# A change to a kernel

A Trainium2 kernel in raw Bass. Each change is traced through the code before it is run; then its result is given, and at the end why.

## The inputs

From the reference program:

~~~python
D_MODEL = 1024
BATCH = 1
SEQ = 512
DEPTH = 1
MEM_LEN = 256
EPS = 1e-6
SSD_HEADS = 16
SSD_HEAD_DIM = 64
SSD_WIDTH = SSD_HEADS * SSD_HEAD_DIM
SSD_GROUPS = 4
SSD_STATE = 128
CONV_WIDTH = 4
SSD_CHUNK = 128
CONV_CH = SSD_WIDTH + 2 * SSD_GROUPS * SSD_STATE
DA_HEADS = 8
DA_HEAD_DIM = 64
DA_V_DIM = 2 * DA_HEAD_DIM
DA_WIDTH = DA_HEADS * DA_V_DIM
Q_BLOCK = 128
NUM_BUCKETS = 32
MAX_DISTANCE = 128
IN_SIZES = (SSD_WIDTH, CONV_CH, SSD_HEADS, DA_WIDTH, DA_WIDTH, DA_WIDTH)
IN_WIDTH = SSD_WIDTH + CONV_CH + SSD_HEADS + 3 * DA_WIDTH
MIX_WIDTH = SSD_WIDTH + DA_WIDTH
CROSS_HEADS = 4
CROSS_HEAD_DIM = D_MODEL // CROSS_HEADS
D_FF = 2816
N_ATTN_HEADS = 8
HEAD_DIM = 64
ATTN_WIDTH = N_ATTN_HEADS * HEAD_DIM
CONV_GROUPS = 8
CONV_WIDTH_2 = 512
CONV_K = 3
D_FF_2 = 4 * D_MODEL
PLE_DIM = 256
SPLIT_SIZES = (ATTN_WIDTH, ATTN_WIDTH, ATTN_WIDTH, CONV_WIDTH_2, CONV_WIDTH_2, CONV_WIDTH_2, D_MODEL, D_MODEL)
D_IN = sum(SPLIT_SIZES)
_drawn_inputs = setup_inputs
def setup_inputs(seed=0):
    out = dict(first_inputs(seed))
    for name, value in second_inputs(seed + 1).items():
        if name != "x":
            out[name + "_2"] = value
    return out
def setup_inputs(seed=0):
    import zlib
    import numpy as np
    out = dict(_drawn_inputs(seed))
    spreads = {}
    factors = {'norm_ffn1_w': 3.701,
     'conv_b': 5.553,
     'd_skip': 5.176,
     'ssd_norm_w': 3.892,
     'subln_w': 4.89,
     'norm_cross_w': 8.0,
     'norm_mem_w': 8.0,
     'norm_ffn2_w': 6.735,
     'g_ple_2': 23.659}
    for name, (base, spread) in spreads.items():
        noise = np.random.default_rng([zlib.crc32(name.encode()), seed]).standard_normal(out[name].shape)
        drawn = base * np.exp(spread * noise) if base else spread * noise
        out[name] = __import__('jax').numpy.asarray(drawn.astype(out[name].dtype))
    for name, factor in factors.items():
        out[name] = (out[name] * factor).astype(out[name].dtype)
    return out
~~~

## The kernel

This version passes the check below. Parts that the changes do not touch are left out, as marked.

~~~python
from contextlib import ExitStack
import numpy as np
import concourse.bass as bass
from concourse import mybir
F32 = mybir.dt.float32
F32R = mybir.dt.float32r
ALU = mybir.AluOpType
ACT = mybir.ActivationFunctionType
AX_X = mybir.AxisListType.X
ds = bass.ds
P = 128
S = 512
TT = S // P
D = 1024
# ... lines 15 to 24 left out
NEG = -3.0e38
MASK = 1.0e30
SH, SHD, SG, SN = 16, 64, 4, 128
# ... lines 28 to 60 left out
HT = S // 2
# ... lines 62 to 76 left out
def build(nc, wstream, xT, memT, pT, cols_d, rows_d, wdt_d, relb_d, consts_d, onehot_d, pen_d, out):
    ctx = ExitStack()
    with ctx:
        sems = {}
        def sem(name):
            if name not in sems:
                sems[name] = ctx.enter_context(nc.semaphore(name))
            return sems[name]
        def norm_sem(step):
            return sem(f"norm_{step}")
        def norm_count(step, name, k):
# ... lines 88 to 90 left out
            more = {"root": 2, "row": 1}.get(step, 0)
            return n + k + (more if n > NORMS.index("n_fin") else 0)
        def gx_count(stage, k):
            return (OPERANDS.index(stage) + (stage == "pmlp")) * DC + k
# ... lines 95 to 98 left out
        def post_count(name, k):
            return POSTS.index(name) * 2 * DC + k
        def half_count(stage, k):
            return (SPLIT["o2"][1] if stage == "down_b" else 0) + k
        def tok(a):
            return slice(a * HT, (a + 1) * HT)
# ... lines 105 to 117 left out
        gx_hi = fixed("gx_hi", [DC, S], F32R)
        gx_lo = fixed("gx_lo", [DC, S], F32R)
# ... lines 120 to 158 left out
        def col(name, i):
            return cols[:, COLS[name] + i:COLS[name] + i + 1]
# ... lines 161 to 289 left out
        early_sq = at("early_sq", 2, [4, HT])
        def post_square(name, idx):
            a, m = divmod(idx, DC)
            return early_sq[:, idx, :] if name == "pmlp" and idx < 4 else post_sq[:, m, tok(a)]
# ... lines 294 to 304 left out
        PLE_BANK = {0: 2, 1: 3, 2: 4, 3: 5, 4: 3, 5: 4, 6: 5, 7: 0}
        PROJ_BANK = {0: 0, 1: 1, 2: 6, 3: 2, 4: 1, 5: 6, 6: 2, 7: 3}
        PLE_UNIT = {m: UNIT0["ple2a"] + n for m, n in enumerate((0, 1, 2, 3, 6, 7, 9, 10))}
        PROJ_UNIT = {j: UNIT0["ple2a"] + n for j, n in enumerate((4, 5, 8, 11))}
        ple_o = at("ple_o", 36, [DC, S])
        bank = [ctx.enter_context(nc.psum_tensor(f"bank{i}", [P, S], F32)) for i in range(8)]
        bias_r = nc.dram_tensor("bias_rows", (AH, BIAS_W + 1), F32, kind="Internal").ap()
        cum_r = nc.dram_tensor("cum_rows", (TT, SH, P), F32, kind="Internal").ap()
        bias_t = nc.dram_tensor("bias_spread", (AH, P, BIAS_W + 1), F32, kind="Internal").ap()
        unit_raw = [sem(f"unit_raw{i}") for i in range(RING)]
        unit_hi = sem("unit_hi")
        unit_lo = sem("unit_lo")
        unit_done = sem("unit_done")
        tile_free = sem("tile_free")
        def wait(eng, s, value):
            if not isinstance(value, int) or value > 0:
                eng.wait_ge(s, value)
        def blocks(eng, n, body, peel=0):
            for i in range(peel):
                body(i)
            if n - peel == 1:
                body(n - 1)
# ... lines 327 to 332 stand in the diff
            n = 2 + 6 * p + 2 * slot
            return tuple(i for i in (n, n + 1) if i < SIDE)
        VALUE_BANK = [1, 0, 1, 0]
        def values_before(n):
            return max(0, (n - 4) // 6)
        SIDE_BANK = [(n + values_before(n) + 1) % 2 for n in range(SIDE)]
        def side_before(n):
            same = [i for i in range(n) if SIDE_BANK[i] == SIDE_BANK[n]]
            return same[-1] + 1 if same else 0
        block = ctx.enter_context(nc.Block())
        @block.sync
        def _(sp):
            x_d = xT.rearrange("(m p) s -> p m s", p=P)
            for s in range(RING):
                sp.dma_start(w_raw[:, s, :], wstream[s]).then_inc(unit_raw[s], 16)
                for a, e in (((0, 1), (1, 2)), ((2, 4),), ((4, 6),), ((6, 8),))[s]:
                    sp.dma_start(x[:, a:e, :], x_d[:, a:e, :]).then_inc(sem(f"x_in{a}"), 16)
            for dst, src in ((consts[:, :], consts_d), (wdt[:, :, :], wdt_d),
                             (rows[:, :], bass.AP(rows_d.tensor, 0, [[0, P], [1, NROWS]]))):
                sp.dma_start(dst, src).then_inc(sem("setup_in"), 16)
            for dst, src in ((relb[0:32, :], relb_d), (onehot[0:32, :], onehot_d), (pen[0:AH, :], pen_d)):
                sp.dma_start(dst, src).then_inc(sem("small_in"), 16)
# ... lines 355 to 364 left out
        def _(pool):
            def split_unit(r, s, parts=4):
                pool.wait_ge(unit_hi, r * RING + (s + 1))
                for q in range(parts):
                    part = slice(q * UNIT // 4, (q + 1) * UNIT // 4)
                    ins = nc.gpsimd.tensor_tensor(w_lo[:, s, part], w_raw[:, s, part], w_hi[:, s, part].bitcast(F32),
                                                  ALU.subtract)
                ins.then_inc(unit_lo, 1)
# ... lines 373 to 376 left out
            def post_sums(name, a, e):
                for idx in range(a, e):
                    h = tok(idx // DC)
                    pool.wait_ge(sem("post_squared"), post_count(name, idx + 1))
                    if idx % DC == 0:
                        nc.gpsimd.tensor_copy(post_sum[:, h], post_square(name, idx)).then_inc(sem("post_summed"), 1)
                        continue
                    pool.wait_ge(sem("post_summed"), post_count(name, idx))
                    nc.gpsimd.tensor_tensor(post_sum[:, h], post_sum[:, h], post_square(name, idx), ALU.add)\
# ... lines 386 to 409 left out
        def _(pe):
# ... lines 411 to 460 left out
            def split_tail(stage, rhs, chunks, hooks):
# ... lines 462 to 464 left out
                for a in range(2):
                    for j in range(count):
# ... lines 467 to 473 left out
                        for k in range(chunks):
# ... lines 475 to 477 left out
                            mm = products(U % RING, k % UC, bank[n % 2][:, 0:HT], [r[:, tok(a)] for r in rhs(k)],
# ... lines 479 to 485 left out
            def group_by_halves(stage, name, hooks, second=3):
                at_block = dict(hooks)
                def part(a, k, j):
                    if k == 0 and a == j // 3:
                        pe.wait_ge(unit_lo, UNIT0[stage] + j + 1)
                    mm = products((UNIT0[stage] + j) % RING, k, bank[2 + j][:, tok(a)],
                                  [r[:, tok(a)] for r in gx(k)], k == 0, k == DC - 1)
                    if a == 1 and k == DC - 1 and j < 3:
                        mm.then_inc(unit_done, 1)
                for a in range(2):
                    for k in range(DC):
                        pe.wait_ge(sem("gx_lo_done"), gx_count(name, a * DC + k + 1))
# ... lines 498 to 505 left out
            def tail_of_group(stage, hooks):
                at_block = dict(hooks)
                def block_of(i):
                    for j in range(4):
                        T = TILE0[stage] + i * 4 + j
                        if first(i):
                            if j < 3:
                                continue
# ... lines 514 to 518 left out
                        dst = bank[5][:, tok(0)] if first(i) else bank[j][:, :]
                        for k in range(DC):
                            mm = products((UNIT0[stage] + j) % RING, k, dst,
                                          [r[:, tok(0)] for r in gx(k)] if first(i) else gx(k), k == 0, k == DC - 1)
# ... lines 523 to 526 left out
            def half_norm(name, summed, a):
# ... lines 528 to 533 left out
                def row():
                    pe.wait_ge(norm_sem("col"), norm_count("col", f"{name}{a}", 1))
# ... lines 536 to 538 left out
                    mm.then_inc(norm_sem("row"), 1)
                return stat, row
# ... lines 541 to 562 left out
            def norm_hooks(name, summed, stats=1, together=1):
                def stat():
                    if name == NORMS[0]:
                        pe.wait_ge(sem("setup_in"), 16 * 3)
                    if summed in POSTS:
                        pe.wait_ge(sem("post_summed"), post_count(summed, 2 * DC))
# ... lines 569 to 578 left out
                def row():
                    pe.wait_ge(norm_sem("col"), norm_count("col", name, 1))
# ... lines 581 to 583 left out
                    mm.then_inc(norm_sem("row"), 1)
                    if stats == 2:
# ... lines 586 to 588 left out
                        mm.then_inc(norm_sem("row"), 1)
                return (((together - 1, UC - 1), stat), ((together, 3), row))
            gx = lambda k: (gx_hi[:, k, :], gx_lo[:, k, :])
            def gx_ready(name):
                return lambda k: pe.wait_ge(sem("gx_lo_done"), gx_count(name, k + 1))
# ... lines 594 to 598 left out
            def opening_group():
                def high(j, k):
# ... lines 601 to 603 left out
                    nc.tensor.matmul(bank[j][:, :], w, gx_hi[:, k, :], start=(k == 0), stop=False)
                    nc.tensor.matmul(bank[j][:, :], w, gx_lo[:, k, :], start=False, stop=False)
                def low(j, ks):
                    if ks[0] == 0:
                        pe.wait_ge(unit_lo, j + 1)
                    for k in ks:
                        mm = nc.tensor.matmul(bank[j][:, :], w_lo[:, j, k * P:(k + 1) * P], gx_hi[:, k, :],
                                              start=False, stop=(k == DC - 1))
                    return mm
                pe.wait_ge(sem("dve_chain"), 2)
# ... lines 614 to 645 left out
            for k in range(DC):
                nc.tensor.matmul(bank[6][0:SH, :], wdt_hi[:, k, :], gx_hi[:, k, :], start=(k == 0), stop=False)
                nc.tensor.matmul(bank[6][0:SH, :], wdt_hi[:, k, :], gx_lo[:, k, :], start=False, stop=False)
                mm = nc.tensor.matmul(bank[6][0:SH, :], wdt_lo[:, k, :], gx_hi[:, k, :], start=False,
# ... lines 650 to 677 left out
            for g in range(2):
                token_group("z", g, (gx_hi, gx_lo), TT, 4 * g, order_of=Z_BANKS[g], between=between_z,
                            freed=(0, 2, 3, 4) if g else None)
            def ssd_front(n):
                t, g, b = n // SG, n % SG, n % 2
                tok = slice(t * P, (t + 1) * P)
# ... lines 684 to 687 left out
                nc.tensor.matmul(bank[1][:, 0:P], bc[:, g, tok], bc[:, SG + g, tok], start=True, stop=True)
                nc.tensor.transpose(bank[2 + b][:, 0:P], bc[:, g, tok], ident).then_inc(sem("cell_a"), 1)
# ... lines 690 to 745 left out
            token_group("v", 0, (gx_hi, gx_lo), TT, 8, between=turn_y)
            pe.wait_ge(tile_free, TILE0["mix_ssd"])
            token_group("v", 1, (gx_hi, gx_lo), TT, 12, order_of=V_BANKS, between=turn_y, freed=(0, 0, 9, 10))
# ... lines 749 to 888 left out
            (_, stat), (_, row) = norm_hooks("n_cross", "mix_attn")
            one_tile("cq", 0, range(DC), gx, ready=gx_ready("mix_attn"), then={7: stat})
            one_tile("cq", 1, range(DC), gx, then={3: row})
# ... lines 892 to 943 left out
            token_group("v2", 0, (gx_hi, gx_lo), TT, 20)
# ... lines 945 to 1032 left out
            (_, stat), (_, row) = norm_hooks("n_mlp", "post")
            tail_of_group("up_a", {1: stat, 7: row})
# ... lines 1035 to 1046 left out
            (_, stat), (_, row) = norm_hooks("n_ple", "pmlp")
            pe.wait_ge(sem("p_lo"), 2)
            def gate(m, hooks=()):
# ... lines 1050 to 1055 left out
                some = tok(0) if m == 3 else slice(0, S)
# ... lines 1057 to 1079 left out
            row()
# ... lines 1081 to 1088 left out
        def _(act):
            chain = [0]
            def link(ins):
                chain[0] += 1
                ins.then_inc(sem("act_chain"), 1)
                act.wait_ge(sem("act_chain"), chain[0])
            def round_unit(v, j):
# ... lines 1096 to 1103 left out
                nc.scalar.copy(w_hi[:, j, :], w_raw[:, j, :]).then_inc(unit_hi, 1)
# ... lines 1105 to 1110 left out
            def norm(name, stats=1, width=D):
                act.wait_ge(norm_sem("stat"), norm_count("stat", name, 1))
                if stats == 1:
                    ins = nc.scalar.activation(root_col[:, 0:TT], bank[7][:, 0:TT], ACT.Sqrt, bias=eps_col[:, :],
                                               scale=1.0 / width)
                else:
                    ins = nc.scalar.activation(root_col[:, :], bank[7][:, 0:2 * TT], ACT.Copy, scale=1.0 / width)
                ins.then_inc(norm_sem("root"), 1)
            def next_operand(stage, weight, i, j, m, T, src, src_ready):
                act.wait_ge(src_ready, T)
                nc.scalar.activation(tile_of(gx_hi, m), tile_of(src, m), ACT.Copy, scale=col_at(weight, m))\
                  .then_inc(sem("gx_hi_done"), 1)
                act.wait_ge(sem("summed"), sum_count(stage, m + 1))
                nc.scalar.activation(square[:, :], tile_of(src, m), ACT.Square).then_inc(sem("squared"), 1)
            def residual_stage(stage, weight, per, body=4, peel=0, beside=None, behind=None, rounded=None):
                def block_of(i):
                    for j in range(body):
# ... lines 1128 to 1132 left out
                        next_operand(stage, weight, i, j, m, TILE0[stage] + m + 1, x, tile_free)
# ... lines 1134 to 1141 left out
            def token_evac(stage, g, dst, scale, n_tiles, func, factor, between=None, banks=(2, 3, 4, 5), order=range(TT)):
# ... lines 1143 to 1148 left out
                for t in order[:n_tiles]:
                    nc.scalar.activation(dst[:, t, g * S:(g + 1) * S], bank[banks[t]][:, :], func,
                                         scale=scale[:, t:t + 1]).then_inc(sem("token_free"), 1)
            def ffn(name, norm_name, weight, out_peel=0):
                def block_of(i):
                    for j in range(2):
# ... lines 1155 to 1166 left out
                        nc.scalar.copy(tile_of(ff_hi, c), ff_act[:, :]).then_inc(sem("ffn_act_hi"), 1)
# ... lines 1168 to 1170 left out
                residual_stage(f"{name}_out", weight, 3) if name == "ffn1" else final_residual()
            def final_residual():
                def block_of(i):
                    for j in range(4):
# ... lines 1175 to 1179 left out
                        nc.scalar.activation(square[:, :], tile_of(x, m), ACT.Square)\
                          .then_inc(sem("squared"), 1)
                        act.wait_ge(sem("xw_ready"), m + 1)
                        nc.scalar.activation(tile_of(gx_hi, m), tile_of(x, m), ACT.Copy,
                                             scale=col_at("g_pre_mix_2", m)).then_inc(sem("gx_hi_done"), 1)
                        nc.scalar.activation(square2[:, :], tile_of(x, m), ACT.Square)\
# ... lines 1186 to 1190 left out
            for m in range(DC):
                if m < 2 or m % 2 == 0:
                    act.wait_ge(sem(f"x_in{m}"), 16)
                nc.scalar.activation(gx_hi[:, m, :], x[:, m, :], ACT.Copy, scale=col("norm_ffn1_w", m))\
                  .then_inc(sem("gx_hi_done"), 1)
                if m in (1, 3):
                    round_unit(m // 2 + 1, m // 2 + 1)
            for m in range(DC):
                nc.scalar.activation(load_sq[:, m, :], x[:, m, :], ACT.Square).then_inc(sem("squared"), 1)
            act.wait_ge(sem("setup_in"), 16 * 3)
            nc.scalar.copy(wdt_hi[:, :, :], wdt[:, :, :]).then_inc(sem("wdt_hi"), 1)
# ... lines 1202 to 1223 left out
            z_factor = (norm_sem("col"), norm_count("col", "n_mix", 1))
# ... lines 1225 to 1246 left out
            for n in range(TT * SG + 2):
                if n < TT * SG:
# ... lines 1249 to 1253 left out
                    for r in range(GH):
                        h = g * GH + r
                        ins = nc.scalar.activation(seg[:, b, r, :], cum_row[b][:, r * P:(r + 1) * P], ACT.Relu,
                                                   bias=cum[:, t, h:h + 1], scale=-1.0)
                    link(ins)
                    if n + 2 < TT * SG:
                        load_row(n + 2)
                    nc.scalar.activation(decay[:, b, :, :], seg[:, b, :, :], ACT.Exp, scale=-1.0)\
# ... lines 1262 to 1264 left out
                    nc.scalar.copy(b_tok[:, b, :], bank[2 + b][:, 0:P]).then_inc(sem("b_copied"), 1)
                    wait(act, sem("cell_done"), n - 1)
                    for r in range(GH):
                        h = g * GH + r
                        skip = rows[:, ROWS["d_skip"] + h:ROWS["d_skip"] + h + 1]
                        ins = nc.scalar.activation(y_a[b][:, r, :], xs_tok[:, t, h * SHD:(h + 1) * SHD], ACT.Copy,
                                                   scale=skip)
                    ins.then_inc(sem("y_skip"), 1)
                if n > 1:
# ... lines 1274 to 1276 left out
                    nc.scalar.activation(ysq_tmp[:, :], z_tok[:, t, g * 256:(g + 1) * 256], ACT.Square,
                                         accum_out=y_sq[:, n - 2:n - 1]).then_inc(sem("y_squared"), 1)
            act.wait_ge(sem("y_squared"), TT * SG)
            nc.scalar.activation(y_root[:, :], y_sq[:, :], ACT.Sqrt, bias=eps_col[:, :], scale=1.0 / 256)\
# ... lines 1281 to 1289 left out
            v_factor = (norm_sem("col"), norm_count("col", "n_mix", 1))
            def round_y(j):
                act.wait_ge(sem("ys_turned"), j + 1)
                nc.scalar.activation(ys_hi[:, j, :], bank[7][:, :], ACT.Copy,
                                     scale=col("ssd_norm_w", j)).then_inc(sem("ys_hi"), 1)
            token_evac("v", 0, v_tok, rstd_col, TT, ACT.Copy, v_factor, between=round_y)
            token_evac("v", 1, v_tok, rstd_col, TT, ACT.Copy, v_factor, between=round_y, banks=V_BANKS,
                       order=(2, 3, 0, 1))
            def exps(h, n0, n1):
                for n in range(n0, n1):
# ... lines 1300 to 1302 left out
                    nc.scalar.activation(seg, seg, ACT.Exp, bias=amin[:, h % 2, c * 4 + i:c * 4 + i + 1], scale=-1.0,
                                         accum_out=rsum[:, h % 2, c * 4 + i:c * 4 + i + 1])\
                      .then_inc(sem("exped"), 1)
            def high(h):
                act.wait_ge(sem("o_turned"), h + 1)
                nc.scalar.activation(o_hi[:, h, :], bank[TURN_BANK[h]][:, :], ACT.Copy, scale=subln[:, :])\
                  .then_inc(sem("o_hi"), 1)
            for h in range(AH + 1):
# ... lines 1311 to 1315 left out
                if h > 0:
                    act.wait_ge(sem("turned"), h)
                    wait(act, sem("o_mm"), h - 1)
                    nc.scalar.copy(w_T[:, 0:S], bank[5][:, :]).then_inc(sem("wT_act"), 1)
# ... lines 1320 to 1331 left out
                if h > 0:
                    act.wait_ge(sem("o_copied"), h)
                    wait(act, sem("o_squared"), h - 1)
                    for t in range(TT):
                        n = (h - 1) * TT + t
                        ins = nc.scalar.activation(o_sq[:, t * P:(t + 1) * P], o_un[:, h - 1, t * P:(t + 1) * P],
                                                   ACT.Square, accum_out=o_ssq[:, n:n + 1])
                    ins.then_inc(sem("o_squared"), 1)
# ... lines 1340 to 1342 left out
            def memory_tile(m):
# ... lines 1344 to 1346 left out
                nc.scalar.activation(m_sq[:, :], m_T[:, m, :], ACT.Square).then_inc(sem("m_square"), 1)
                nc.scalar.activation(m_hi[:, m, :], m_T[:, m, :], ACT.Copy, scale=col("norm_mem_w", m))\
# ... lines 1349 to 1352 left out
            def memory_root(m):
                if m == 5:
                    act.wait_ge(sem("m_stat"), 1)
                    nc.scalar.activation(m_root[:, :], bank[6][:, 0:MT], ACT.Sqrt, bias=eps_col[:, :], scale=1.0 / D)\
# ... lines 1357 to 1366 left out
            for g in range(2):
                token_evac("cv", g, vx, m_rstd, MT, ACT.Copy, (sem("m_col"), 1), banks=CV_BANKS[g])
# ... lines 1369 to 1372 left out
            for n in range(XH * TT + 4):
                if n < XH * TT:
                    act.wait_ge(sem("x_min"), n + 1)
                    wait(act, sem("x_turned"), n - 3)
                    nc.scalar.activation(px[:, n % 4, :], bank[2 + n % 2][:, 0:ML], ACT.Exp,
                                         bias=xmin[:, n:n + 1], scale=-1.0, accum_out=xsum[:, n:n + 1])\
                      .then_inc(sem("x_exp"), 1)
                if n > 3 and (n - 4) % TT == TT - 1:
                    for e in range(2):
                        c = 2 * ((n - 4) // TT) + e
                        act.wait_ge(sem("ox_mm"), c + 1)
                        nc.scalar.copy(ox_hi[:, c, :], bank[7 - 3 * e][:, :]).then_inc(sem("ox_hi"), 1)
# ... lines 1385 to 1396 left out
            token_evac("v2", 0, v2_tok, rstd_col, TT, ACT.Copy, (norm_sem("col"), norm_count("col", "n_fin", 1)))
            def side(n):
                ahead("conv2", 0, SIDE, n)
                if n % 3 == 0 and 0 < n <= 12:
                    c = n // 3 - 1
                    act.wait_ge(sem("cv_out"), c + 1)
                    nc.scalar.copy(cv_hi[:, c, :], cacc[:, :]).then_inc(sem("cv_hi"), 1)
            side(0)
            side(1)
            nc.scalar.copy(stick_r[:, 0:2, :], consts[:, 4 * P:6 * P].rearrange("p (a b) -> p a b", a=2))\
              .then_inc(sem("stick_r"), 1)
            for p in range(KP + 1):
# ... lines 1409 to 1418 left out
                if p > 0:
                    act.wait_ge(sem("o2_mm"), 2 * p)
                    nc.scalar.copy(o2_hi[:, p - 1, :], bank[VALUE_BANK[p - 1]][:, :]).then_inc(sem("o2_hi"), 1)
                if p < KP:
                    for h in (2 * p, 2 * p + 1):
                        act.wait_ge(sem("sp_masked"), h + 1)
                        wait(act, sem("o2_mm"), h - 1)
                        nc.scalar.copy(sp_hi[h % 2][:, :], sp_buf[h % 2][:, :]).then_inc(sem("sp_hi"), 1)
# ... lines 1427 to 1430 left out
                if p < KP:
                    for h in (2 * p, 2 * p + 1):
                        act.wait_ge(sem("c_mm"), h + 1)
                        for bk in range(3):
                            n = S if bk < 2 else 2 * P
                            ins = nc.scalar.activation(w_buf[h % 2][:, bk * S:bk * S + n],
                                                       bank[2 + 3 * (h % 2) + bk][:, 0:n], ACT.Exp)
                        ins.then_inc(sem("w_exp"), 1)
                for n in side_tiles(p, 2)[1:]:
                    side(n)
            for c in range(8):
                for g in (c, c + 8):
                    act.wait_ge(tile_free, TILE0["gates2"] + g + 1)
                    nc.scalar.activation(gates[:, g, :], gates[:, g, :], ACT.Sigmoid,
                                         bias=col("b_gate_2", g)).then_inc(sem("gate_sig"), 1)
            with act.Fori(0, 2) as i:
                for j in range(4):
                    ahead("branch2", i, 4, j)
                    c = i * 4 + j
                    act.wait_ge(sem("mixed"), c + 1)
                    nc.scalar.copy(tile_of(gx_hi, c), br_m[:, :]).then_inc(sem("gx_hi_done"), 1)
            def whole_square(stage, name, src, m):
                act.wait_ge(tile_free, TILE0[stage] + m + 1)
                act.wait_ge(sem("summed"), sum_count(name, m + 1))
                nc.scalar.activation(square[:, :], tile_of(src, m), ACT.Square).then_inc(sem("squared"), 1)
            def half_square(stage, name, src, a, j):
                start, count, per = SPLIT[stage]
                if a == 0:
                    act.wait_ge(sem("half_free"), half_count(stage, j + 1))
                else:
                    act.wait_ge(tile_free, TILE0[stage] + start + j + 1)
                act.wait_ge(sem("summed"), sum_count(name, start + a * count + j + 1))
                nc.scalar.activation(square[:, 0:HT], src[:, start + j, tok(a)], ACT.Square)\
                  .then_inc(sem("squared"), 1)
            def half_root(name, a):
                act.wait_ge(norm_sem("stat"), norm_count("stat", f"{name}{a}", 1))
                nc.scalar.activation(root_col[:, 2 * a:2 * a + 2], bank[7 - a][:, 0:2], ACT.Sqrt, bias=eps_col[:, :],
                                     scale=1.0 / D).then_inc(norm_sem("root"), 1)
            def half_evict(j):
                m = SPLIT["o2"][0] + j
                act.wait_ge(unit_done, UNIT0["o2"] + m + 1)
                nc.scalar.copy(y_o2[:, m, tok(1)], bank[(SPLIT["o2"][1] + j) % 2][:, 0:HT]).then_inc(tile_free, 1)
                half_square("o2", "o2", y_o2, 1, j)
# ... lines 1474 to 1481 stand in the diff
                    act.wait_ge(unit_done, UNIT0["ple2a"])
                nc.scalar.activation(post_square(name, idx), x[:, m, tok(a)], ACT.Square)\
                  .then_inc(sem("post_squared"), 1)
            def post(name, weight, idxs):
                for idx in idxs:
                    post_high(name, weight, idx)
                    post_squared(name, idx)
            for m in range(4):
                ahead("o2", 0, 4, m)
                whole_square("o2", "o2", y_o2, m)
            ahead("o2", 0, 4, 4)
            for j in range(4):
                half_square("o2", "o2", y_o2, 0, j)
            half_root("n_post", 0)
            ahead("o2", 0, 4, 5)
            half_square("o2", "o2", y_o2, 1, 0)
            post_high("post", "g_pre_mlp_2", 0)
            ahead("o2", 0, 4, 6)
            half_evict(1)
            post_high("post", "g_pre_mlp_2", 1)
            post_squared("post", 0)
            ahead("o2", 0, 4, 7)
            half_evict(2)
            post_high("post", "g_pre_mlp_2", 2)
            post_squared("post", 1)
# ... lines 1507 to 1510 left out
            post_squared("post", 2)
            post_high("post", "g_pre_mlp_2", 5)
            half_root("n_post", 1)
            post_squared("post", 3)
            post_high("post", "g_pre_mlp_2", 6)
            post_squared("post", 4)
            post_squared("post", 5)
            post_high("post", "g_pre_mlp_2", 7)
            post_squared("post", 6)
            post_squared("post", 7)
            for idx in range(8, 16):
                post_high("post", "g_pre_mlp_2", idx)
                post_squared("post", idx)
            for uu in (1, 2, 3):
                ahead("up_a", 0, 4, uu)
            def up_stage(stage, half):
                def block_of(i):
                    for j in range(4):
# ... lines 1529 to 1534 left out
                        nc.scalar.copy(tile_of(up_hi, c), up_a[:, :]).then_inc(sem("up_hi"), 1)
# ... lines 1536 to 1543 left out
            for k in range(2):
                nc.scalar.copy(p_hi[:, k, :], p_T[:, k, :]).then_inc(sem("p_hi"), 1)
# ... lines 1546 to 1558 left out
            post_squared("pmlp", 0)
            post_squared("pmlp", 1)
# ... lines 1561 to 1579 left out
        def _(dve):
            chain = [0]
            def link(ins):
                chain[0] += 1
                ins.then_inc(sem("dve_chain"), 1)
                dve.wait_ge(sem("dve_chain"), chain[0])
# ... lines 1586 to 1588 left out
            def norm_column(name):
                dve.wait_ge(norm_sem("root"), norm_count("root", name, 1))
                nc.vector.reciprocal(rstd_col[:, :], root_col[:, 0:TT]).then_inc(norm_sem("col"), 1)
            def norm_row(name):
                dve.wait_ge(norm_sem("row"), norm_count("row", name, 1))
# ... lines 1594 to 1597 left out
            def add_square(stage, m):
                dve.wait_ge(sem("squared"), square_count(stage, m + 1))
                dve.wait_ge(sem("summed"), sum_count(stage, m + 1))
                nc.vector.tensor_tensor(sumsq[:, :], sumsq[:, :], square[:, :], ALU.add).then_inc(sem("summed"), 1)
            def add_square2(m):
                dve.wait_ge(sem("squared2"), m + 1)
                dve.wait_ge(sem("summed2"), m + 1)
                nc.vector.tensor_tensor(sumsq2[:, :], sumsq2[:, :], square2[:, :], ALU.add)\
                  .then_inc(sem("summed2"), 1)
            def split_lo(stage, weight, m, src):
                dve.wait_ge(sem("gx_hi_done"), gx_count(stage, m + 1))
                nc.vector.scalar_tensor_tensor(out=tile_of(gx_lo, m), in0=tile_of(src, m),
                                               scalar=col_at(weight, m), in1=tile_of(gx_hi, m).bitcast(F32),
                                               op0=ALU.mult, op1=ALU.subtract).then_inc(sem("gx_lo_done"), 1)
            def residual_stage(stage, weight, per, alpha, norm_name, body=4, peel=0, beside=None, behind=None, banks=2, shift=0):
                start_sums()
                def block_of(i):
                    for j in range(body):
                        m = i * body + j
                        dve.wait_ge(unit_done, UNIT0[stage] + m * per + per)
                        nc.vector.scalar_tensor_tensor(out=tile_of(x, m), in0=bank[(j + shift) % banks][:, :],
                                                       scalar=alpha, in1=tile_of(x, m), op0=ALU.mult, op1=ALU.add)\
# ... lines 1620 to 1622 left out
                        split_lo(stage, weight, m, x)
# ... lines 1624 to 1627 left out
            def scaled_tiles(stage, dst, count, scale=None, body=4, row=None, first=0, banks=2):
                def block_of(i):
                    for j in range(body):
                        c = i * body + j
                        dve.wait_ge(unit_done, UNIT0[stage] + first + c + 1)
                        src = bank[j % banks][:, 0:(row or rstd_row).shape[1]]
                        r = (row or rstd_row)[:, :]
                        if scale is None:
                            ins = nc.vector.tensor_tensor(tile_of(dst, c), src, r, ALU.mult)
                        else:
                            ins = nc.vector.scalar_tensor_tensor(out=tile_of(dst, c), in0=src, scalar=scale, in1=r,
                                                                 op0=ALU.mult, op1=ALU.mult)
                        ins.then_inc(tile_free, 1)
                blocks(dve, count // body, block_of)
            def ffn(name, norm_name, weight):
# ... lines 1643 to 1665 left out
                if name == "ffn1":
                    residual_stage("ffn1_out", weight, 3, 0.5, "n_mix")
# ... lines 1668 to 1670 left out
                def out_block(i):
                    for j in range(4):
# ... lines 1673 to 1675 left out
                        nc.vector.scalar_tensor_tensor(out=xm, in0=bank[j % 2][:, :], scalar=0.5, in1=xm,
                                                       op0=ALU.mult, op1=ALU.add).then_inc(tile_free, 1)
# ... lines 1678 to 1697 left out
            for m in range(DC):
                dve.wait_ge(sem("squared"), square_count("load", m + 1))
                dve.wait_ge(sem("summed"), sum_count("load", m + 1))
                nc.vector.tensor_tensor(sumsq[:, :], sumsq[:, :], load_sq[:, m, :], ALU.add).then_inc(sem("summed"), 1)
# ... lines 1702 to 1714 left out
            def conv_block(i):
                for j in range(4):
# ... lines 1717 to 1725 left out
                    nc.vector.tensor_scalar(conv_acc[:, :], conv_in[:, 0:S], col_at("conv_w", c),
                                            col_at("conv_b", c), ALU.mult, ALU.add).then_inc(sem("xbc_conv"), 1)
                    for k in range(1, 4):
                        dve.wait_ge(sem("xbc_conv"), c * 4 + k)
                        nc.vector.scalar_tensor_tensor(out=conv_acc[:, :], in0=conv_in[:, k:k + S],
                                                       scalar=col_at("conv_w", c + 16 * k), in1=conv_acc[:, :],
                                                       op0=ALU.mult, op1=ALU.add).then_inc(sem("xbc_conv"), 1)
# ... lines 1733 to 1738 left out
            for t in range(TT):
                ins = nc.vector.scalar_tensor_tensor(out=dt_pre[:, t, :], in0=bank[6][:, t * SH:(t + 1) * SH],
                                                     scalar=rstd_col[:, t:t + 1], in1=bias,
                                                     op0=ALU.mult, op1=ALU.add)
            link(ins)
# ... lines 1744 to 1799 left out
            def ssd_back(n):
# ... lines 1801 to 1806 left out
                nc.vector.tensor_tensor(y_b[:, :, :], r4(bank[4 + b][:, 0:256]), y_a[b][:, :, :], ALU.add)\
                  .then_inc(sem("y_step"), 1)
                if t > 0:
# ... lines 1810 to 1812 left out
                    nc.vector.tensor_tensor(y_b[:, :, :], y_b[:, :, :], y_c[:, :, :], ALU.add)\
# ... lines 1814 to 1816 left out
                    nc.vector.tensor_tensor(state[:, g, :, :], r4(bank[6 + b][:, 0:256]), state[:, g, :, :],
                                            ALU.add)
# ... lines 1819 to 1840 left out
            for j in range(DC):
                dve.wait_ge(sem("ys_hi"), j + 1)
                nc.vector.scalar_tensor_tensor(out=ys_lo[:, j, :], in0=bank[7][:, :],
                                               scalar=col("ssd_norm_w", j), in1=ys_hi[:, j, :].bitcast(F32),
# ... lines 1845 to 1847 left out
            def lambda_dots():
                for n, (a, b) in enumerate((("lambda_q1", "lambda_k1"), ("lambda_q2", "lambda_k2"))):
                    nc.vector.tensor_tensor_reduce(lam_tmp[:, :], r(a), r(b), 1.0, 0.0, ALU.mult, ALU.add,
                                                   lam[:, n:n + 1]).then_inc(sem("lam_dots"), 1)
                    dve.wait_ge(sem("lam_dots"), n + 1)
                link(nc.vector.tensor_scalar(subln[:, :], col("subln_w", 0), 1.0 - LAMBDA_INIT, None, ALU.mult))
            def lambda_value():
                dve.wait_ge(sem("lam_exp"), 1)
                link(nc.vector.tensor_tensor(lam[:, 4:5], lam[:, 3:4], lam[:, 2:3], ALU.subtract))
                link(nc.vector.tensor_scalar(lam[:, 5:6], lam[:, 4:5], -LAMBDA_INIT, None, ALU.add))
            def variance(h):
                dve.wait_ge(sem("o_squared"), h + 1)
                nc.vector.scalar_tensor_tensor(out=o_root[:, h * TT:(h + 1) * TT],
                                               in0=o_ssq[:, h * TT:(h + 1) * TT], scalar=1.0 / AV,
                                               in1=o_eps[:, h * TT:(h + 1) * TT], op0=ALU.mult, op1=ALU.add)\
# ... lines 1863 to 1883 left out
            def combine(h, beside=None):
# ... lines 1885 to 1891 left out
                for i in range(TT):
# ... lines 1893 to 1896 left out
                    ins = nc.vector.scalar_tensor_tensor(out=p0, in0=p1, scalar=ratio[:, b, i:i + 1], in1=p0,
                                                         op0=ALU.mult, op1=ALU.add)
                ins.then_inc(sem("diffed"), 1)
            def biased(h, n):
# ... lines 1901 to 1903 left out
                nc.vector.tensor_tensor_reduce(
                    prob[:, h % 2, c, P * (i * (i + 1) // 2):P * ((i + 1) * (i + 2) // 2)],
                    score_at(h, i, c), bias_h[h % 2][:, S - w:S], 1.0, -NEG, ALU.add, ALU.min,
                    amin[:, h % 2, c * 4 + i:c * 4 + i + 1]).then_inc(sem("score_read"), 1)
            for h in range(AH):
# ... lines 1909 to 1928 left out
                nc.vector.tensor_tensor(x[:, h, :], bank[1][:, :], x[:, h, :], ALU.add).then_inc(tile_free, 1)
# ... lines 1930 to 1944 left out
            def memory_tile(m):
                dve.wait_ge(sem("m_square"), m + 1)
                dve.wait_ge(sem("m_sum"), m + 1)
                nc.vector.tensor_tensor(m_sum[:, :], m_sum[:, :], m_sq[:, :], ALU.add).then_inc(sem("m_sum"), 1)
                dve.wait_ge(sem("m_hi"), m + 1)
                nc.vector.scalar_tensor_tensor(out=m_lo[:, m, :], in0=m_T[:, m, :], scalar=col("norm_mem_w", m),
# ... lines 1951 to 1965 left out
            scaled_tiles("ck", kx_T, 8, row=m_row, banks=CK_BANKS)
# ... lines 1967 to 1997 left out
            link(nc.vector.tensor_scalar(fin[:, 8:12], root_col[:, 0:4], EPS, None, ALU.add))
# ... lines 1999 to 2004 left out
            nc.vector.tensor_tensor(rstd_col[:, :], fin[:, 24:28], fin[:, 28:32], ALU.mult)\
              .then_inc(norm_sem("col"), 1)
            dve.wait_ge(norm_sem("row"), norm_count("row", "n_fin", 1))
            nc.vector.tensor_copy(rstd_row[:, :], bank[7][:, :]).then_inc(norm_sem("ready"), 1)
            dve.wait_ge(norm_sem("row"), norm_count("row", "n_fin", 2))
# ... lines 2010 to 2020 left out
            def side(n):
# ... lines 2022 to 2034 left out
                if n % 3 == 1:
                    dve.wait_ge(tile_free, TILE0["conv2"] + n + 1)
                    link(nc.vector.tensor_tensor(cprod[:, 2:2 + S], cc_t[:, :], cu_t[:, :], ALU.mult))
                    link(nc.vector.tensor_scalar(cacc[:, :], cprod[:, 0:S], col("w_conv_2", c), None, ALU.mult))
                    for k in (1, 2):
                        link(nc.vector.scalar_tensor_tensor(out=cacc[:, :], in0=cprod[:, k:k + S],
                                                            scalar=col("w_conv_2", 4 * k + c), in1=cacc[:, :],
                                                            op0=ALU.mult, op1=ALU.add))
# ... lines 2043 to 2053 left out
            for p in range(KP + 1):
# ... lines 2055 to 2063 left out
                for h in pair:
# ... lines 2065 to 2080 left out
                    for j in (3, 2):
                        v = at_j(j, 0)[:, 0:P]
                        ins = nc.vector.tensor_tensor(v, v, tri_lt, ALU.mult)
                    link(ins)
                    nc.vector.tensor_tensor(at_j(2, 1), at_j(2, 1), at_j(3, 0), ALU.add)
                    for j in (1, 0):
                        v = at_j(j, 0)[:, 0:P]
                        ins = nc.vector.tensor_tensor(v, v, tri_lt, ALU.mult)
                    link(ins)
                    nc.vector.tensor_tensor(at_j(1, 1), at_j(1, 1), at_j(2, 0), ALU.add).then_inc(sem("sp_masked"), 1)
# ... lines 2091 to 2106 left out
                for h in pair:
                    dve.wait_ge(sem("w_exp"), h + 1)
                    for j in range(TT):
                        w = w_buf[h % 2][:, diag[j]:diag[j] + P]
                        ins = nc.vector.scalar_tensor_tensor(out=w, in0=w, scalar=-NEG, in1=tri_lt, op0=ALU.min,
                                                             op1=ALU.mult)
                    ins.then_inc(sem("w_masked"), 1)
                for n in side_tiles(p, 2)[1:]:
                    side(n)
            with dve.Fori(0, 2) as i:
                for j in range(4):
# ... lines 2118 to 2125 left out
                    nc.vector.tensor_tensor(br_m[:, :], br_a[:, :], br_b[:, :], ALU.add).then_inc(sem("mixed"), 1)
                    dve.wait_ge(sem("gx_hi_done"), gx_count("branch2", c + 1))
                    nc.vector.tensor_tensor(tile_of(gx_lo, c), br_m[:, :], tile_of(gx_hi, c).bitcast(F32),
                                            ALU.subtract).then_inc(sem("gx_lo_done"), 1)
            start_sums()
            def add_half(name, stage, a, j):
                start, count, per = SPLIT[stage]
                n = start + a * count + j
                dve.wait_ge(sem("squared"), square_count(name, n + 1))
                dve.wait_ge(sem("summed"), sum_count(name, n + 1))
                nc.vector.tensor_tensor(sumsq[:, tok(a)], sumsq[:, tok(a)], square[:, 0:HT], ALU.add)\
                  .then_inc(sem("summed"), 1)
            def half_ready(stage, a, j):
                start, count, per = SPLIT[stage]
                if a == 0:
                    dve.wait_ge(sem("half_done"), half_count(stage, j + 1))
                else:
                    dve.wait_ge(unit_done, UNIT0[stage] + (start + j + 1) * per)
                return bank[(a * count + j) % 2][:, 0:HT], start + j, tile_free if a else sem("half_free")
            def half_column(name, a):
                dve.wait_ge(norm_sem("root"), norm_count("root", f"{name}{a}", 1))
                nc.vector.reciprocal(rstd_col[:, 2 * a:2 * a + 2], root_col[:, 2 * a:2 * a + 2])\
                  .then_inc(norm_sem("col"), 1)
            def post(name, norm_name, weight, next_weight, src, idxs):
# ... lines 2150 to 2156 stand in the diff
                    if idx < 0:
                        low(-1 - idx)
                        continue
                    a, m = divmod(idx, DC)
                    row, pn = bank[7 - a][:, 0:HT], bank[7 - a][:, HT:S]
                    if m == 0:
                        dve.wait_ge(norm_sem("row"), norm_count("row", f"{norm_name}{a}", 1))
                    wait(dve, sem(f"{name}_x"), idx)
                    link(nc.vector.scalar_tensor_tensor(out=pn, in0=src[:, m, tok(a)], scalar=col(weight, m), in1=row,
                                                        op0=ALU.mult, op1=ALU.mult))
                    nc.vector.tensor_tensor(x[:, m, tok(a)], pn, x[:, m, tok(a)], ALU.add)\
                      .then_inc(sem(f"{name}_x"), 1)
            LOW = [-1 - idx for idx in range(2 * DC)]
            def o2_post(*idxs):
                post("post", "n_post", "g_post_mix_2", "g_pre_mlp_2", y_o2, idxs)
            def o2_half(a, j):
                src, m, freed = half_ready("o2", a, j)
                nc.vector.tensor_copy(y_o2[:, m, tok(a)], src).then_inc(freed, 1)
                add_half("o2", "o2", a, j)
            for m in range(4):
                dve.wait_ge(unit_done, UNIT0["o2"] + m + 1)
                nc.vector.tensor_copy(y_o2[:, m, :], bank[m % 2][:, :]).then_inc(tile_free, 1)
                add_square("o2", m)
            for j in range(4):
                o2_half(0, j)
            half_column("n_post", 0)
            o2_half(1, 0)
            o2_post(0, 1, LOW[0], 2)
            add_half("o2", "o2", 1, 1)
            o2_post(LOW[1], 3, 4, LOW[2])
            add_half("o2", "o2", 1, 2)
            o2_post(LOW[3], 5)
# ... lines 2189 to 2197 stand in the diff
                def block_of(i):
                    for j in range(4):
                        c = i * 4 + j
                        if first(i) and j == 0 and half == 0:
                            norm("n_mlp")
                        dve.wait_ge(unit_done, UNIT0[stage] + c + 1)
                        src = bank[2 + j] if first(i) and half == 0 else bank[j]
                        nc.vector.tensor_tensor(up_t[:, :], src[:, :], rstd_row[:, :], ALU.mult)\
                          .then_inc(tile_free, 1)
                        dve.wait_ge(tile_free, TILE0[stage] + c + 1)
                        nc.vector.scalar_tensor_tensor(out=up_a[:, :], in0=up_t[:, :], scalar=0.0, in1=up_t[:, :],
                                                       op0=ALU.max, op1=ALU.mult).then_inc(sem("up_act"), 1)
                        dve.wait_ge(sem("up_hi"), half * HC + c + 1)
                        nc.vector.tensor_tensor(tile_of(up_lo, c), up_a[:, :],
                                                tile_of(up_hi, c).bitcast(F32), ALU.subtract)\
                          .then_inc(sem("up_lo"), 1)
                blocks(dve, 4, block_of, peel=1 - half)
            up_stage("up_a", 0)
            def down_block(i):
                for j in range(4):
                    m = i * 4 + j
                    dve.wait_ge(unit_done, UNIT0["down_a"] + m * 2 + 2)
                    nc.vector.tensor_copy(tile_of(f_acc, m), bank[j % 2][:, :]).then_inc(tile_free, 1)
# ... lines 2221 to 2227 left out
            def down_post(*idxs):
                post("pmlp", "n_pmlp", "g_post_mlp_2", "g_ple_2", f_acc, idxs)
            def down_evict(a, j):
                src, m, freed = half_ready("down_b", a, j)
                fm = f_acc[:, m, tok(a)]
                nc.vector.tensor_tensor(fm, src, fm, ALU.add).then_inc(freed, 1)
            def down_half(a, j):
                down_evict(a, j)
                add_half("down", "down_b", a, j)
            for m in range(6):
                dve.wait_ge(unit_done, UNIT0["down_b"] + m * 2 + 2)
                nc.vector.tensor_tensor(f_acc[:, m, :], bank[m % 2][:, :], f_acc[:, m, :], ALU.add).then_inc(tile_free, 1)
                add_square("down", m)
            down_half(0, 0)
            down_half(0, 1)
            half_column("n_pmlp", 0)
            down_post(0, 1)
            down_evict(1, 0)
            down_post(LOW[0])
            add_half("down", "down_b", 1, 0)
            down_post(2, LOW[1], 3, LOW[2])
            down_evict(1, 1)
            down_post(4, LOW[3])
# ... lines 2251 to 2257 stand in the diff
            def gate(m):
                dve.wait_ge(unit_done, PLE_UNIT[m] + 1)
                nc.vector.tensor_tensor(ple_t[:, m % 2, :], bank[PLE_BANK[m]][:, :], rstd_row[:, :], ALU.mult)\
                  .then_inc(tile_free, 1)
            def result(m):
                dve.wait_ge(sem("ple_sig"), m + 1)
                if m % 2 == 0:
                    dve.wait_ge(sem("proj_done"), m // 2 + 1)
                else:
                    dve.wait_ge(unit_done, PROJ_UNIT[m // 2] + 1)
                nc.vector.tensor_tensor(ple_o[:, m, :], bank[PROJ_BANK[m]][:, :], ple_g[:, m % 2, :], ALU.mult)\
                  .then_inc(sem("proj_out"), 1)
                dve.wait_ge(sem("proj_out"), m + 1)
                nc.vector.tensor_tensor(ple_o[:, m, :], ple_o[:, m, :], x[:, m, :], ALU.add)\
                  .then_inc(sem("out_ready"), 1)
            for j in range(DC // 2):
                gate(2 * j)
                gate(2 * j + 1)
                result(2 * j)
                result(2 * j + 1)
def _cols(v, n):
    return np.ascontiguousarray(np.asarray(v).reshape(n, P).T)
# ... lines 2280 to 2357 left out
~~~

## The check

Each version is built for the chip and then run in the instruction-level simulator with its race detector on. The run must end, and the outputs must be finite and agree with the reference within bounds. A version can fail by a data race, a semaphore race, a deadlock, NaN or inf, wrong values, a read of memory that it has not written, or a refusal by the build. The simulator fills memory that was never written with NaN and refuses most reads of bytes that still belong to an earlier tile.

## Change 1, to the kernel above

~~~diff
--- before.py
+++ after.py
@@ -327,6 +327,8 @@
             elif n > peel:
                 with eng.Fori(peel, n) as i:
                     body(i)
+        def x_copy(m):
+            return bank[(0, 1, 7)[m % 3]][:, 0:HT]
         SIDE = 28
         KP = KH // 2
         def side_tiles(p, slot):
@@ -1474,8 +1476,12 @@
             def post_high(name, weight, idx):
                 a, m = divmod(idx, DC)
                 act.wait_ge(sem(f"{name}_x"), idx + 1)
-                nc.scalar.activation(gx_hi[:, m, tok(a)], x[:, m, tok(a)], ACT.Copy, scale=col(weight, m))\
-                  .then_inc(sem("gx_hi_done"), 1)
+                ins = nc.scalar.activation(gx_hi[:, m, tok(a)], x[:, m, tok(a)], ACT.Copy, scale=col(weight, m))
+                if a == 1:
+                    if m > 2:
+                        act.wait_ge(sem("gx_lo_done"), gx_count(name, idx - 2))
+                    ins = nc.scalar.copy(x_copy(m), x[:, m, tok(1)])
+                ins.then_inc(sem("gx_hi_done"), 1)
             def post_squared(name, idx):
                 a, m = divmod(idx, DC)
                 if name == "pmlp" and idx == 4:
@@ -2150,7 +2156,7 @@
                 def low(idx):
                     a, m = divmod(idx, DC)
                     dve.wait_ge(sem("gx_hi_done"), gx_count(name, idx + 1))
-                    nc.vector.scalar_tensor_tensor(out=gx_lo[:, m, tok(a)], in0=x[:, m, tok(a)],
+                    nc.vector.scalar_tensor_tensor(out=gx_lo[:, m, tok(a)], in0=x_copy(m) if a else x[:, m, tok(a)],
                                                    scalar=col(next_weight, m), in1=gx_hi[:, m, tok(a)].bitcast(F32),
                                                    op0=ALU.mult, op1=ALU.subtract).then_inc(sem("gx_lo_done"), 1)
                 for idx in idxs:
@@ -2189,9 +2195,10 @@
             add_half("o2", "o2", 1, 3)
             o2_post(LOW[4], 6, LOW[5])
             half_column("n_post", 1)
-            o2_post(7, LOW[6])
+            o2_post(7, LOW[6], LOW[7])
             dve.wait_ge(tile_free, TILE0["o2"] + TILES["o2"])
-            for idx in range(8, 16):
+            o2_post(8)
+            for idx in range(9, 16):
                 o2_post(idx, LOW[idx - 1])
             o2_post(LOW[15])
             def up_stage(stage, half):
@@ -2251,7 +2258,8 @@
             add_half("down", "down_b", 1, 1)
             down_post(5, LOW[4], 6, LOW[5])
             half_column("n_pmlp", 1)
-            for idx in range(7, 16):
+            down_post(7, LOW[6], LOW[7], 8)
+            for idx in range(9, 16):
                 down_post(idx, LOW[idx - 1])
             down_post(LOW[15])
             norm("n_ple")
~~~

### Trace

**Step 1. Hunks in order.**
- Hunk 1 adds `x_copy(m)`, which returns `bank[(0, 1, 7)[m % 3]][:, 0:HT]`: PSUM banks 0, 1 and 7, 256 fp32 columns.
- Hunk 2 (ACT `post_high`): for `a == 1` a second ACT instruction copies `x[:, m, tok(1)]` to `x_copy(m)`, preceded for `m > 2` by a wait on `gx_lo_done`. The `gx_hi_done` increment moves to the last instruction.
- Hunk 3 (DVE `low`): in0 is `x_copy(m)` when `a` is 1.
- Hunk 4 (DVE, o2): `LOW[7]` moves ahead of the `tile_free` wait, then post 8, then pairs from 9.
- Hunk 5 (DVE, down): 7, LOW 6, LOW 7, 8, then pairs from 9.

**Step 2. Names and operands.** `bank`, `tok` and `HT` are defined before any engine body runs, and `m` is a Python integer in both callers. A ScalarE write of F32 to PSUM is legal by the Trainium skill's PSUM page. The DVE instruction has one PSUM tensor input (in0) and one SBUF tensor input (`gx_hi`), within the limit of one PSUM tensor. The copy is fp32 to fp32, so `col * x - gx_hi` keeps its value.

**Step 3. Does `gx_hi_done` still cover the `gx_hi` write?** The gx_hi activation has no increment of its own at `a == 1`. Both instructions are on ACT, whose queue the PSUM page calls strict FIFO, with engine-attached updates firing on completion. The `gx_lo_done` wait between them only delays the copy. The kernel uses the same shape for `y_skip`, where four activations share the last one's increment. One increment per idx remains, so `gx_count` holds: idx 8 gives base+9, and idx 15 gives base+16.

**Step 4. Rotation of the three copies.** m = 0..7 takes banks 0,1,7,0,1,7,0,1. At idx 11 (m=3) ACT waits for `gx_count(name, 9)`. `low(8)` makes the count base+9, so bank 0 has been read before it is overwritten. At idx 13 (m=5) the wait is base+11, which is `low(10)`, the reader of bank 7. At idx 15 (m=7) it is base+13, which is `low(12)`, bank 1. DVE issues lows in ascending order. Copies in flight beside a low are in other banks, so ACT and DVE do not meet in one bank.

**Step 5. Does bank 7 still hold the half-0 row when m=2 is copied?** For `a == 0`, DVE uses `bank[7]` for both `row` and `pn`. ACT reaches copy idx 10 only after `{name}_x` is at least 11. Each x add waits for its predecessor's count, and the pn result is linked before the add reads it. So idx 0..7 have finished with bank 7. Half 1 uses bank 6, which no copy touches.

**Step 6. Are banks 0 and 1 evicted in o2?** Half blocks use `bank[(a*4 + j) % 2]`. ACT evicts j=1,2,3 of half 1 from banks 1,0,1, and DVE evicts j=0 from bank 0. DVE then waits `tile_free` for all o2 tiles before `o2_post(8)`, and ACT writes bank 0 only after `post_x` reaches 9. That chain covers PE writes too, since each eviction follows `unit_done`. Moving `LOW[7]` before the wait is harmless, because `a` is 0 there and it reads SBUF x.

**Step 7. Banks 0 and 1 in down.** `down_b` half 1 has j=0 in bank 0 and j=1 in bank 1, both evicted by DVE through `down_evict(1, 0)` and `down_evict(1, 1)`. Both come before `down_post(4, LOW[3])`. The copy at idx 8 needs `pmlp_x` at 9, so each eviction is earlier on DVE and ordered through that semaphore.

**Step 8. Does PE write banks 0, 1 or 7 while copies are live?** For up_a, `group_by_halves` writes `bank[2 + j]`, banks 2 to 5, and waits `gx_lo_done` up to `a*DC + k + 1` = 16 on its last trip. `tail_of_group` then starts with bank 5 and later uses banks 0..3. All eight copies have been read once the count is 16. The `n_mlp` stat, which uses bank 7, hangs on that tail and is also after 16. The wait on `post_summed` alone would not cover LOW 15, but the wait on `gx_lo_done` does.

**Step 9. The same question in the ple stage.** `PLE_BANK` puts gates 0..3 in banks 2..5, but `PROJ_BANK` puts results 0 and 1 in banks 0 and 1. Could a projection run as filler during half 1? Its unit is `UNIT0["ple2a"] + 4`, and the ring indexes a four-entry tuple, so RING is at most 4. That unit reuses a slot held by gates 0..3, and a full gate needs every gx tile. With the group form, `unit_done` for j=0 comes only at a=1, k=7, behind `gx_lo_done` 16. The issuing lines are left out, as are those for ring reloads. The printed bank map and unit order place the projections after the copies. `norm("n_ple")` on DVE also follows `LOW[15]`.

**Step 10. Deadlock.** ACT idx 11 waits for low(8). That low needs only `gx_hi_done` 9, already given by ACT idx 8, and DVE reaches it after post 9. DVE at idx 12 needs its own `_x` count and not ACT's idx 12. LOW 11 needs ACT idx 11, which needs LOW 8: no cycle. For idx 15, ACT needs LOW 12, issued after post 13. For the moved `LOW[7]`, ACT's `post_high` 7 needs `_x` 8, given by DVE just before. In o2 ACT's printed list places `half_root("n_post", 1)` before it, and `half_column` has already consumed that root. The row for half 1, awaited at post 8, formerly came before LOW 7 could be issued. PE therefore cannot need more now. Part of ACT's pmlp order is left out, but an earlier LOW 7 only releases PE sooner.

**Step 11. Other readers of x and neighbours.** For half 1, DVE no longer reads x in `low`. ACT reads it before signalling `gx_hi_done`. The next writer of those columns in o2's case is the pmlp post, a whole MLP later and behind those signals. `post_squared` is unchanged, and Pool reads only its squares. The first half keeps its old operand.

**Step 12. Weighing.** No fault was found. The riskiest new access is the copy into bank 7 at idx 10, with the projections' use of banks 0 and 1 next. The first is closed by `act.wait_ge(sem(f"{name}_x"), idx + 1)`. The reuse of the banks is closed by the `gx_lo_done` waits on ACT and PE. The forecast is a pass, with the remaining doubt in the left-out PE lines of the ple stage.

Verdict before the run: it passes the check (chance of passing: 88 in 100).

### Result

The version passed the check. It also gave the right result on a Trainium2 chip.

## Why change 1 passed

A near version failed with a data race:

~~~text
PsumBankConflict: PSUM bank conflict (core 0): Activation READ(bank6) and the earlier DVE READ(bank6) both use PSUM bank 6, partitions 0-31, and nothing orders them: the earlier instruction is DVE instruction #1260 and engine Activation is only synchronized with DVE instructions through #1259.
[cut]
~~~

From that version to this one (the hunks that bear on the fault; one other is left out):

~~~diff
--- before.py
+++ after.py
@@ -328,6 +328,6 @@
                 with eng.Fori(peel, n) as i:
                     body(i)
-        def post_place(m):
-            return bank[6][:, HT:S] if m % 3 == 0 else bank[7][:, 0:HT] if m % 3 == 1 else bank[7][:, HT:S]
+        def x_copy(m):
+            return bank[(0, 1, 7)[m % 3]][:, 0:HT]
         SIDE = 28
         KP = KH // 2
@@ -1476,19 +1476,13 @@
             def post_high(name, weight, idx):
                 a, m = divmod(idx, DC)
+                act.wait_ge(sem(f"{name}_x"), idx + 1)
+                ins = nc.scalar.activation(gx_hi[:, m, tok(a)], x[:, m, tok(a)], ACT.Copy, scale=col(weight, m))
                 if a == 1:
-                    act.wait_ge(sem(f"{name}_x"), idx + 1)
-                    nc.scalar.activation(gx_hi[:, m, tok(1)], post_place(m), ACT.Copy, scale=col(weight, m))\
-                      .then_inc(sem("gx_hi_done"), 1)
-                    return
-                act.wait_ge(sem(f"{name}_x"), idx + 1)
-                nc.scalar.activation(gx_hi[:, m, tok(a)], x[:, m, tok(a)], ACT.Copy, scale=col(weight, m))\
-                  .then_inc(sem("gx_hi_done"), 1)
+                    if m > 2:
+                        act.wait_ge(sem("gx_lo_done"), gx_count(name, idx - 2))
+                    ins = nc.scalar.copy(x_copy(m), x[:, m, tok(1)])
+                ins.then_inc(sem("gx_hi_done"), 1)
             def post_squared(name, idx):
                 a, m = divmod(idx, DC)
-                if a == 1:
-                    nc.scalar.copy(x[:, m, tok(1)], post_place(m))
-                    nc.scalar.activation(post_square(name, idx), post_place(m), ACT.Square)\
-                      .then_inc(sem("post_squared"), 1)
-                    return
                 if name == "pmlp" and idx == 4:
                     act.wait_ge(unit_done, UNIT0["ple2a"])
@@ -2171,15 +2165,10 @@
                         continue
                     a, m = divmod(idx, DC)
-                    row, pn = bank[7 - a][:, 0:HT], post_place(m) if a else bank[7][:, HT:S]
+                    row, pn = bank[7 - a][:, 0:HT], bank[7 - a][:, HT:S]
                     if m == 0:
                         dve.wait_ge(norm_sem("row"), norm_count("row", f"{norm_name}{a}", 1))
                     wait(dve, sem(f"{name}_x"), idx)
-                    if a == 1 and m > 2:
-                        dve.wait_ge(sem("post_squared"), post_count(name, idx - 2))
                     link(nc.vector.scalar_tensor_tensor(out=pn, in0=src[:, m, tok(a)], scalar=col(weight, m), in1=row,
                                                         op0=ALU.mult, op1=ALU.mult))
-                    if a == 1:
-                        nc.vector.tensor_tensor(pn, pn, x[:, m, tok(1)], ALU.add).then_inc(sem(f"{name}_x"), 1)
-                        continue
                     nc.vector.tensor_tensor(x[:, m, tok(a)], pn, x[:, m, tok(a)], ALU.add)\
                       .then_inc(sem(f"{name}_x"), 1)
~~~

The version holds because ACT stays out of bank 6 while DVE uses it for all of half 1. DVE takes `row, pn = bank[7 - a][:, 0:HT], bank[7 - a][:, HT:S]`, so every post of idx 8 to 15 reads bank 6. ACT reads `x` in SBUF and writes only `x_copy(m)` in banks 0, 1 and 7.

The near version had `post_place(m)` return `bank[6][:, HT:S]` for `m % 3 == 0`, and ACT read it in `post_high` and `post_squared`. The wait on `{name}_x` orders ACT after the finished post. It does not order ACT against DVE's next instruction, likely the following multiply, which reads `row` in bank 6. That fits "synchronized with DVE instructions through #1259" against #1260, though the message does not name the source lines. Both accesses are reads in one bank. The Trainium skill's PSUM page states that reads against reads of one bank and quadrant collide too, even at disjoint columns, and the message agrees.

Reuse of a copy bank is closed by `act.wait_ge(sem("gx_lo_done"), gx_count(name, idx - 2))`. Idx 11 needs low(8), idx 13 needs low(10) and idx 15 needs low(12). Removing that wait was not run. The first bank 7 copy, at idx 10, waits for `{name}_x` at 11, after half 0 has left bank 7.

The trace in hindsight. The forecast was right. Step 5 decided it with "Half 1 uses bank 6, which no copy touches", which is the property the near version lacked; step 4 supplied the rotation counts. The wait values recount as base+9, base+11 and base+13 for idx 11, 13 and 15, and the last trip of `group_by_halves` waits for 16.

Step 9 rested on left-out PE lines for when the projections write banks 0 and 1. Step 6 took the third ACT eviction from left-out lines, and step 10 left part of ACT's pmlp order open. The pass settles those doubts for the simulator's orderings and deadlock check, and the chip result was also right.

To carry over. When a value is handed from DVE to ACT through PSUM, list every bank that DVE's next instructions still read, because a wait on the finished producer does not keep ACT's read of that same bank apart from the next DVE read, even at other columns.
